# How the Vector engine credits `consumed` in layer A's pair loop when the low half of a weight slot is made by a Pool accumulate DMA

A Trainium2 kernel in raw Bass, reviewed for correctness before it was run.

## The reference

~~~python
import jax, jax.numpy as jnp
from jax import lax
import numpy as np
D_MODEL = 1024
BATCH = 1
SEQ = 512
DEPTH = 2
EXPAND = 2
E_WIDTH = EXPAND * D_MODEL
CONV_W = 3
CHUNK = 128
SG_HEADS = 8
SG_HEAD_DIM = E_WIDTH // SG_HEADS
N_MIXERS = 2
N_A = (DEPTH + 1) // 2
N_B = DEPTH // 2
EPS = 1e-6
kernel_name = "hybrid_shortconv_gmlp_adaln_encoder"
def _rmsnorm(x, g):
    xf = x.astype(jnp.float32)
    y = xf * lax.rsqrt(jnp.mean(xf * xf, axis=-1, keepdims=True) + EPS)
    return (y * g.astype(jnp.float32)).astype(x.dtype)
def _layernorm(x, g, b):
    xf = x.astype(jnp.float32)
    mu = jnp.mean(xf, axis=-1, keepdims=True)
    var = jnp.mean(jnp.square(xf - mu), axis=-1, keepdims=True)
    y = (xf - mu) * lax.rsqrt(var + EPS)
    return (y * g.astype(jnp.float32) + b.astype(jnp.float32)).astype(x.dtype)
def _modulation(c, w_mod, b_mod):
    m = jax.nn.silu(c) @ w_mod + b_mod
    shift, scale, gate = jnp.split(m, 3, axis=-1)
    return shift[:, None, :], scale[:, None, :], gate[:, None, :]
def _short_conv_mixer(h, w_in, w_conv, w_out):
    proj = h @ w_in
    z, bg, cg, xh = jnp.split(proj, 4, axis=-1)
    y = cg * xh
    yp = jnp.pad(y, ((0, 0), (1, 1), (0, 0)))
    y = (yp[:, :-2] * w_conv[:, 0] + yp[:, 1:-1] * w_conv[:, 1]
         + yp[:, 2:] * w_conv[:, 2])
    y = bg * y * jax.nn.silu(z)
    return y @ w_out
def _spatial_gating_mixer(h, w_in, ln_g, ln_b, w_s, b_s, w_out):
    bsz, s, _ = h.shape
    proj = h @ w_in
    z = proj[..., :E_WIDTH]
    uv = jax.nn.gelu(proj[..., E_WIDTH:], approximate=False)
    u, v = jnp.split(uv, 2, axis=-1)
    v = _layernorm(v, ln_g, ln_b)
    vc = v.reshape(bsz, s // CHUNK, CHUNK, SG_HEADS, SG_HEAD_DIM)
    sv = jnp.einsum('gpq,bnqge->bnpge', w_s, vc) + b_s.T[None, None, :, :, None]
    sv = sv.reshape(bsz, s, E_WIDTH)
    y = u * sv * jax.nn.silu(z)
    return y @ w_out
def setup_inputs(seed: int = 0) -> dict:
    key = jax.random.key(seed)
    ks = jax.random.split(key, 16)
    f32 = jnp.float32
    D, E = D_MODEL, E_WIDTH
    x = jax.random.normal(ks[0], (BATCH, SEQ, D), f32)
    c = jax.random.normal(ks[1], (BATCH, D), f32)
    norm_g = 1.0 + 0.05 * jax.random.normal(ks[2], (DEPTH, D), f32)
    w_mod = 0.2 * D ** -0.5 * jax.random.normal(ks[3], (DEPTH, D, 3 * D), f32)
    b_mod = 0.02 * jax.random.normal(ks[4], (DEPTH, 3 * D), f32)
    a_w_in = D ** -0.5 * jax.random.normal(ks[5], (N_A, D, 4 * E), f32)
    a_w_conv = CONV_W ** -0.5 * jax.random.normal(ks[6], (N_A, E, CONV_W), f32)
    a_w_out = E ** -0.5 * jax.random.normal(ks[7], (N_A, E, D), f32)
    b_w_in = D ** -0.5 * jax.random.normal(ks[8], (N_B, D, 3 * E), f32)
    b_ln_g = 1.0 + 0.05 * jax.random.normal(ks[9], (N_B, E), f32)
    b_ln_b = 0.02 * jax.random.normal(ks[10], (N_B, E), f32)
    b_w_s = CHUNK ** -0.5 * jax.random.normal(ks[11], (N_B, SG_HEADS, CHUNK, CHUNK), f32)
    b_b_s = 1.0 + 0.1 * jax.random.normal(ks[12], (N_B, SG_HEADS, CHUNK), f32)
    b_w_out = E ** -0.5 * jax.random.normal(ks[13], (N_B, E, D), f32)
    final_g = 1.0 + 0.05 * jax.random.normal(ks[14], (D,), f32)
    return {"x": x, "c": c, "norm_g": norm_g, "w_mod": w_mod, "b_mod": b_mod,
            "a_w_in": a_w_in, "a_w_conv": a_w_conv, "a_w_out": a_w_out,
            "b_w_in": b_w_in, "b_ln_g": b_ln_g, "b_ln_b": b_ln_b,
            "b_w_s": b_w_s, "b_b_s": b_b_s, "b_w_out": b_w_out,
            "final_g": final_g}
def reference(x, c, norm_g, w_mod, b_mod, a_w_in, a_w_conv, a_w_out,
              b_w_in, b_ln_g, b_ln_b, b_w_s, b_b_s, b_w_out, final_g):
    for i in range(DEPTH):
        shift, scale, gate = _modulation(c, w_mod[i], b_mod[i])
        h = _rmsnorm(x, norm_g[i]) * (1.0 + scale) + shift
        j = i // N_MIXERS
        if i % N_MIXERS == 0:
            y = _short_conv_mixer(h, a_w_in[j], a_w_conv[j], a_w_out[j])
        else:
            y = _spatial_gating_mixer(h, b_w_in[j], b_ln_g[j], b_ln_b[j],
                                      b_w_s[j], b_b_s[j], b_w_out[j])
        x = x + gate * y
    return _rmsnorm(x, final_g)
_drawn_inputs = setup_inputs
def setup_inputs(seed=0):
    import zlib
    import numpy as np
    out = dict(_drawn_inputs(seed))
    spreads = {}
    factors = {'norm_g': 5.288, 'b_mod': 3.064, 'b_ln_g': 45.952, 'b_ln_b': 189.746, 'b_b_s': 23.921}
    for name, (base, spread) in spreads.items():
        noise = np.random.default_rng([zlib.crc32(name.encode()), seed]).standard_normal(out[name].shape)
        drawn = base * np.exp(spread * noise) if base else spread * noise
        out[name] = __import__('jax').numpy.asarray(drawn.astype(out[name].dtype))
    for name, factor in factors.items():
        out[name] = (out[name] * factor).astype(out[name].dtype)
    return out
~~~

## The kernel before

This version failed with a semaphore race:

~~~text
SemaphoreRace: DVE (I-2842) increments semaphore 104:consumed from 32 to 33 and is not ordered after SP (I-3742)'s wait for it >= 32, which can be met by DVE (I-2836) (incremented it to 32) and also by this update: on hardware the wait may pass after either.
~~~

Parts that the change does not touch are left out, as marked.

~~~python
from contextlib import ExitStack
import numpy as np
import concourse.bass as bass
from concourse import mybir
F32 = mybir.dt.float32
F32R = mybir.dt.float32r
ACT = mybir.ActivationFunctionType
ALU = mybir.AluOpType
P = 128
D = 1024
S = 512
E = 2048
KD = D // P
KE = E // P
NCH = S // P
HALF = S // 2
EPS = 1e-6
SLOT = 1024
RING = 4
N_RSQRT = 6
X_STEPS = KD + 2 + 1
SQUARES = KD + 2
SQ_STEPS = 1 + 6 + 2
SQ_START = 5
DIRECT = (3, 5)
FREE = 2
WARM = (15, 3, 12)
WARM_END = 8
LEAD = 3
PAIRS = KE // 2
DPAIRS = KD // 2
W_AOUT = 8 * PAIRS
W_BV = W_AOUT + 4 * DPAIRS
W_BUZ = W_BV + 16
W_BOUT = W_BUZ + 4 * PAIRS
W_END = W_BOUT + 4 * DPAIRS
Q_END = 4 * DPAIRS + 4 * PAIRS + W_END
Q_MINUS_W = Q_END - W_END
START_ORDER = (["s0"] * 4 + [0] + ["s1"] * 4 + [2, 1] + ["s2"] * 4 + [3] + ["s3"] * 4
               + [5, 4, "m0", 6, "m1", 7, "m2", "m3", 8, 9, 10])
S_AT = [[q for q, what in enumerate(START_ORDER) if what == f"s{kp}"] for kp in range(4)]
CUT_ORDER = [what for what in START_ORDER if not isinstance(what, str)]
Q_START = len(START_ORDER)
A_ORDER = ["m0", 0, 1, "m1", 2, 3, "m2", 4, "m3", 5, 6, 7]
A_MOD_AT = [A_ORDER.index(f"m{k}") for k in range(4)]
A_W_AT = [A_ORDER.index(k) for k in range(8)]
A_Q0 = Q_START - len(A_ORDER)
C_NORM = 0
C_BMOD = C_NORM + 2 * KD
C_C = C_BMOD + 6 * KD
C_LNG = C_C + KD
C_LNB = C_LNG + KE
C_FG = C_LNB + KE
C_CONV = C_FG + KD
N_COL = C_CONV + 3 * KE
def build(nc, stream, xt, cols_d, wst_d, bs_d, out):
    ctx = ExitStack()
    with ctx:
        def sb(name, shape, dt=F32):
            return ctx.enter_context(nc.sbuf_tensor(name, shape, dt))
        def sem(name):
            return ctx.enter_context(nc.semaphore(name))
# ... lines 63 to 77 left out
        ssum = sb("ssum", [P, S])
        term = sb("term", [P, 2, P])
        acc = sb("acc", [P, 2, S])
        cols = sb("cols", [P, N_COL])
# ... lines 82 to 93 left out
        pp = [ctx.enter_context(nc.psum_tensor(f"pp{b}", [P, S], F32)) for b in range(4)]
        p_aux = ctx.enter_context(nc.psum_tensor("p_aux", [P, 4, S], F32))
        p_small, p_rstd = p_aux[:, 0, :], p_aux[:, 1, :]
        p_pair = [p_aux[:, 2 + u, :] for u in range(2)]
        landed = [sem(f"landed{j}") for j in range(RING)]
        consumed = sem("consumed")
        hi_cut = sem("hi_cut")
        blocks = sem("blocks")
# ... lines 102 to 131 left out
        ALL = slice(0, S)
# ... lines 133 to 144 left out
        def _(sp):
# ... lines 146 to 150 left out
            with sp.Fori(1, Q_END // RING) as r:
                for j in range(RING):
                    sp.wait_ge(consumed, RING * r + (j - RING + 1))
                    sp.dma_start(raw[:, j, :], stream[RING * r + j, :, :]).then_inc(landed[j], 16)
            for n in range(KD):
# ... lines 156 to 161 left out
        def _(pool):
# ... lines 163 to 175 left out
            for k in range(N_RSQRT):
# ... lines 177 to 196 left out
                if k == 0:
                    with pool.Fori(1, PAIRS) as i:
                        for s in range(8):
                            pool.wait_ge(neg_cut, 8 * i + (s + 1 - 8))
                            pool.sem_inc(lo_begun, 1)
                            pool.dma_start(w_lo[:, (s + LEAD) % 4, :].bitcast(F32), raw[:, (A_Q0 + A_W_AT[s]) % 4, :],
                                           accum_op=ALU.add).then_inc(lo_in[(s + LEAD) % 4], 16)
        @block.scalar
        def _(act):
            for s in free_at_start["act"]:
                act.sem_inc(s, FREE)
            def cut_hi(w, slot, land, first=False):
                act.wait_ge(landed[slot[1]], land)
# ... lines 210 to 350 left out
        def _(pe):
            for s in free_at_start["pe"]:
                pe.sem_inc(s, FREE)
            def unit(out, stationary, rhs_hi, rhs_lo, kts, first, last):
                for n, kt in enumerate(kts):
# ... lines 356 to 367 left out
            def mod_columns(pairs, used, begun=False):
                pe.wait_ge(consumed, used)
                for col, parts in pairs:
                    for n, part in enumerate(parts):
# ... lines 372 to 414 left out
            for kp in range(4):
                w = (0, 1, 3, 4)[kp]
                pe.wait_ge(consumed, START_ORDER.index(w) + 1)
                def part(b, u, n, stationary, moving, start, stop):
                    at = slice(S * n + P * (2 * b + u), S * n + P * (2 * b + u + 1))
# ... lines 420 to 440 left out
                w = (2, 5)[kp // 2]
                pe.wait_ge(consumed, START_ORDER.index(w) + 1)
                for u in range(2):
                    for n in range(2):
# ... lines 445 to 451 left out
            for w in (6, 7):
                pe.wait_ge(consumed, START_ORDER.index(w) + 1)
                for u in range(2):
                    unit(pp[2 + u][:, :], weights(w % 4, u), rows(h_hi), rows(h_lo), range(4 * (w - 6), 4 * (w - 5)),
# ... lines 456 to 459 left out
            with pe.Fori(1, PAIRS) as i:
                for s in range(8):
                    q = A_Q0 - 12 + A_W_AT[s + 8 - LEAD] if s < LEAD else A_Q0 + A_W_AT[s - LEAD]
                    pe.wait_ge(consumed, 12 * i + (q + 1))
                    if s == 0:
                        pe.wait_ge(sz_ready, 2 * i + FREE)
# ... lines 466 to 477 left out
            def out_slot(layer, w0, j, s):
                pe.wait_ge(consumed, 4 * j + (w0 + s + Q_MINUS_W + 1))
                pe.wait_ge(y_cut, KE * layer + 4 * (s + 1) + FREE)
            def out_product(layer, w0, j):
# ... lines 482 to 524 left out
            for half in range(2):
# ... lines 526 to 529 left out
                for s in range(4):
                    pe.wait_ge(consumed, W_BV + s + Q_MINUS_W + 1)
                    for n in range(2):
                        pe.wait_ge(h_cut, KD * (1 + half) + 2 * s + n + 1)
# ... lines 534 to 544 left out
            with pe.Fori(1, 4) as c:
                for s in range(4):
                    pe.wait_ge(consumed, 4 * c + (W_BV + s + Q_MINUS_W + 1))
                    for st in range(NCH):
                        if s == 0:
# ... lines 550 to 555 left out
            with pe.Fori(0, PAIRS) as i:
                for s in range(4):
                    pe.wait_ge(consumed, 4 * i + (W_BUZ + s + Q_MINUS_W + 1))
                    if s == 0:
                        pe.wait_ge(u_gelu, 2 * i + FREE)
                    if s == 2:
                        pe.wait_ge(v_gelu, 16)
                        pe.wait_ge(z_silu, 2 * i + FREE)
                    if s == 3:
                        pe.wait_ge(sv_used, 2 * i + 2)
                        for u in range(2):
                            for n in range(NCH):
                                pe.wait_ge(vn_cut, 4 * i + (n + 1))
                                at = slice(P * n, P * (n + 1))
                                o = p_aux[:, 2 * u + n // 2, 256 * (n % 2):256 * (n % 2 + 1)]
                                pe.matmul(o.rearrange("p (a e) -> p a e", a=2), vn_hi[:, u, at],
                                          ws[:, bass.ds(i, 1), :, :].rearrange("q h a p -> q (h a) p"),
                                          start=True, stop=False)
                                mm = pe.matmul(o[:, 0:P], vn_lo[:, u, at],
                                               ws[:, bass.ds(i, 1), 0, :].rearrange("q h p -> q (h p)"),
                                               start=False, stop=True)
                            mm.then_inc(sv_done, 1)
                    for u in range(2):
                        unit(pp[2 * (1 - s // 2) + u][:, :], weights(s, u), rows(h_hi), rows(h_lo),
                             range(4 * (s % 2), 4 * (s % 2) + 4), s % 2 == 0, s % 2 == 1).then_inc(blocks, 1)
            pe.wait_ge(u_gelu, KE + FREE)
            with pe.Fori(0, DPAIRS - 1) as j:
                out_product(1, W_BOUT, j)
            pe.wait_ge(z_silu, KE + FREE)
            pe.wait_ge(sv_used, 2 + KE)
            last_out_product(1, W_BOUT)
            half_sums(1, 1)
            keep_clock(WARM_END)
            broadcast(p_half[1][:, 0:HALF], 6, slice(HALF, S))
        @block.vector
        def _(dve):
            for s in free_at_start["dve"]:
                dve.sem_inc(s, FREE)
            dve.sem_inc(x_updated, 1)
            at = [0]
            def step(ins):
                ins.then_inc(dve_step, 1)
                at[0] = at[0] + 1
                return at[0]
            def after(n):
                dve.wait_ge(dve_step, n)
            def loop(start, end, steps, body):
                base = at[0]
                with dve.Fori(start, end) as i:
                    at[0] = i * steps + (base - start * steps)
                    body(i)
                at[0] = base + (end - start) * steps
            def f32(ap):
                return ap.bitcast(F32)
            def cut_lo(n, slot):
                dve.wait_ge(hi_cut, n)
                dve.tensor_tensor(w_lo[:, slot[0], :], raw[:, slot[1], :], f32(w_hi[:, slot[0], :]),
                                  ALU.subtract).then_inc(consumed, 1)
            def cut_lo_start(w):
                cut_lo(CUT_ORDER.index(w) + 1, (w % 4, START_ORDER.index(w) % 4))
            def cut_lo_late(n, s):
                w = s + LEAD
                cut_lo(4 * n + (w + 1), (w % 4, w % 4))
            start_at = [None, 0]
            def start_tile(kp, kt):
                q, n = S_AT[kp][kt // 2], kt % 2
                a, w = acc[:, kp % 2, :], raw[:, q % 4, S * n:S * (n + 1)]
                if n == 0:
                    dve.wait_ge(landed[q % 4], q_round(q))
                if kt:
                    dve.wait_ge(*start_at)
                    ins = dve.scalar_tensor_tensor(out=a, in0=w, scalar=silu_c[:, kt:kt + 1], in1=a,
                                                   op0=ALU.mult, op1=ALU.add)
                else:
                    ins = dve.tensor_scalar(a, w, silu_c[:, kt:kt + 1], None, ALU.mult)
                if n == 0:
                    start_at[:] = dve_step, step(ins)
                else:
                    ins.then_inc(consumed, 1)
                    start_at[:] = consumed, q + 1
            def release(n):
                dve.wait_ge(direct_done, n + 1)
                dve.sem_inc(consumed, 1)
            def start_tiles(kp, *kts):
                for kt in kts:
                    start_tile(kp, kt)
            def mod_slot(rq, land, half, buf, used, wait_acc=None):
                dve.wait_ge(landed[rq], land)
                if wait_acc is not None:
                    dve.wait_ge(acc_used, wait_acc)
                if half:
                    dve.wait_ge(consumed, used)
                for n in range(4):
                    kt = 4 * half + n
                    w = raw[:, rq, 256 * n:256 * (n + 1)]
                    a = acc[:, buf, 0:256]
                    if kt == 0:
                        ins = dve.tensor_scalar(a, w, silu_c[:, kt:kt + 1], None, ALU.mult)
                    else:
                        if n:
                            after(at[0])
                        ins = dve.scalar_tensor_tensor(out=a, in0=w, scalar=silu_c[:, kt:kt + 1], in1=a,
                                                       op0=ALU.mult, op1=ALU.add)
                    if n < 3:
                        step(ins)
                    else:
                        ins.then_inc(consumed, 1)
            def add_squares(layer, ready, n, src, where):
                dve.wait_ge(sq_ready, ready + (KD + SQUARES * layer))
                dve.wait_ge(sq_added, n + (SQ_START + SQ_STEPS * layer))
                dve.tensor_tensor(ssum[:, where], ssum[:, where], src, ALU.add).then_inc(sq_added, 1)
            def rsqrt(k, src, scale, n):
                dve.tensor_scalar(variance[:, 0:n], src, scale, EPS, ALU.mult, ALU.add).then_inc(var_ready, 1)
            def diagonals(k, n, first):
                dve.wait_ge(power_ready, k)
                for st in range(n):
                    ins = dve.tensor_scalar(work[:, 0, P * (first + st):P * (first + st + 1)], ident[:, :],
                                            rstd[:, st:st + 1], None, ALU.mult)
                    if st < n - 1:
                        step(ins)
                ins.then_inc(diag_ready, 1)
            def scale_pair(kp, scale, where):
                for k in (2 * kp, 2 * kp + 1):
                    dve.tensor_tensor(tmp[:, k % 4, where], x[:, k, where], scale, ALU.mult).then_inc(h_scaled, 1)
            def cut_h_pair(done, kp, where):
                for k in (2 * kp, 2 * kp + 1):
                    cut_h_tile(done, k, where)
            def cut_h_tile(done, k, where):
                dve.wait_ge(h_hi_cut, done + k + 1)
                dve.tensor_tensor(h_lo[:, k, where], tmp[:, k % 4, where], f32(h_hi[:, k, where]),
                                  ALU.subtract).then_inc(h_cut, 1)
            for n, k in enumerate((2, 4, 6, 7)):
                dve.wait_ge(sq_ready, k + 1)
                if n:
                    dve.wait_ge(sq_added, n)
                dve.tensor_tensor(ssum[:, :], ssum[:, :] if n else x_squared(0), x_squared(k),
                                  ALU.add).then_inc(sq_added, 1)
            dve.wait_ge(sc_ready, 1)
            start_tiles(0, 0)
            dve.wait_ge(sq_odd, 2)
            dve.wait_ge(sq_added, 4)
            dve.tensor_tensor(ssum[:, :], ssum[:, :], work[:, 0, :], ALU.add).then_inc(sq_added, 1)
            start_tiles(0, 1)
            dve.wait_ge(stat_sum, 1)
            rsqrt(1, p_rstd[:, 0:NCH], 1.0 / D, NCH)
            start_tiles(0, 2, 4)
            dve.wait_ge(power_ready, 1)
            for st in range(2, 4):
                ins = dve.tensor_scalar(work[:, 0, P * st:P * (st + 1)], ident[:, :], rstd[:, st:st + 1], None,
                                        ALU.mult)
            ins.then_inc(diag_ready, 1)
            start_tiles(0, 6)
            for n in range(len(DIRECT)):
                release(n)
            start_tiles(0, 7)
            dve.wait_ge(rstd_bc, 1)
            scale_pair(0, p_rstd[:, :], ALL)
            for kp in range(4):
                if kp == 2:
                    cut_lo_start(3)
                dve.wait_ge(acc_used, kp + 1)
                k = 2 * kp
                n = step(dve.scalar_tensor_tensor(out=amp[:, k:k + 2], in0=p_small[:, 4 * kp:4 * kp + 2], scalar=1.0,
                                                  in1=cols[:, C_BMOD + KD + k:C_BMOD + KD + k + 2],
                                                  op0=ALU.add, op1=ALU.add))
                m = step(dve.tensor_tensor(mod[:, k:k + 2], p_small[:, 4 * kp + 2:4 * kp + 4],
                                           cols[:, C_BMOD + k:C_BMOD + k + 2], ALU.add))
                after(m)
                dve.tensor_tensor(amp[:, k:k + 2], amp[:, k:k + 2], cols[:, C_NORM + k:C_NORM + k + 2],
                                  ALU.mult).then_inc(amp_ready, 1)
                if kp != 2:
                    cut_lo_start((0, 1, 3, 4)[kp])
                if kp < 3:
                    start_tiles(kp + 1, *((0, 1) if kp in (0, 2) else (0,)))
                cut_h_tile(0, 2 * kp, ALL)
                if kp < 3:
                    start_tiles(kp + 1, *((2, 3) if kp in (0, 2) else (1, 2, 3)))
                if kp < 3:
                    start_tiles(kp + 1, 4, 5, 6, 7)
                if kp % 2 == 0:
                    cut_lo_start((2, 5)[kp // 2])
            def group_slot(i, k):
                if isinstance(i, int):
                    q = START_ORDER.index(f"m{k}")
                    mod_slot(q % 4, q_round(q), k % 2, k // 2, q, 4 if k % 2 == 0 else None)
                else:
                    q = A_Q0 + A_MOD_AT[k]
                    mod_slot(q % 4, 48 * i + q_round(q), k % 2, k // 2, 12 * i + q,
                             2 * i + (3 + k // 2) if k % 2 == 0 else None)
            def convolve(i, u, n, t):
                w = cols[:, bass.ds(2 * i + (C_CONV + KE * t + u), 1)]
                if t == 1:
                    dve.wait_ge(xh_used, 2 * i + (u + 1))
                    return step(dve.tensor_scalar(work[:, u, :], tmp[:, 2 + u, :], w, None, ALU.mult))
                after(n)
                to, fro = ((1, S), (0, S - 1)) if t == 0 else ((0, S - 1), (1, S))
                return step(dve.scalar_tensor_tensor(out=work[:, u, to[0]:to[1]], in0=tmp[:, 2 + u, fro[0]:fro[1]],
                                                     scalar=w, in1=work[:, u, to[0]:to[1]],
                                                     op0=ALU.mult, op1=ALU.add))
            def layer_a(i):
                first = isinstance(i, int)
                def cut(s):
                    if first:
                        cut_lo_start(s + LEAD)
                    else:
                        dve.wait_ge(lo_in[(s + LEAD) % 4], 32 * i + (16 * (s // 4 + 1) - 32))
                        dve.sem_inc(consumed, 1)
                if not first:
                    group_slot(i, 0)
                    cut(0)
                    cut(1)
                    group_slot(i, 1)
                    cut(2)
                    cut(3)
                    group_slot(i, 2)
                else:
                    group_slot(i, 0)
                    cut(3)
                    group_slot(i, 1)
                for u in range(2):
                    dve.wait_ge(cg_ready, 2 * i + (u + 1))
                    dve.wait_ge(blocks, 16 * i + (FREE + (10 if first else 6 + u + 1)))
                    dve.tensor_tensor(tmp[:, 2 + u, :], tmp[:, 2 + u, :], pp[2 + u][:, :],
                                      ALU.mult).then_inc(xh_used, 1)
                cut(4)
                n = [convolve(i, u, None, 1) for u in range(2)]
                n = [convolve(i, u, n[u], 0) for u in range(2)]
                n = [convolve(i, u, n[u], 2) for u in range(2)]
                if first:
                    group_slot(i, 2)
                group_slot(i, 3)
                cut(5)
                cut(6)
                for u in range(2):
                    after(n[u])
                    dve.wait_ge(sz_ready, 2 * i + (FREE + u + 1))
                    n[u] = step(dve.tensor_tensor(work[:, u, :], work[:, u, :], tmp[:, u, :], ALU.mult))
                cut(7)
                for u in range(2):
                    after(n[u])
                    dve.wait_ge(blocks, 16 * i + (FREE + 14 + u + 1))
                    dve.tensor_tensor(work[:, u, :], work[:, u, :], pp[2 + u][:, :], ALU.mult).then_inc(bg_used, 1)
                cut_y(i, bg_used, 2 * i + FREE)
                dve.wait_ge(acc_used, 2 * i + 6)
                step(dve.tensor_tensor(mod[:, bass.ds(4 * i + 16, 4)], p_small[:, 0:4],
                                       cols[:, bass.ds(4 * i + (C_BMOD + 16), 4)], ALU.add))
            def cut_y(i, made, base):
                n = []
                for u in range(2):
                    dve.wait_ge(made, base + (u + 1))
                    n.append(step(dve.tensor_scalar(y_hi[:, bass.ds(2 * i + u, 1), :], work[:, u, :], 1.0, None,
                                                    ALU.mult)))
                for u in range(2):
                    after(n[u])
                    dve.tensor_tensor(y_lo[:, bass.ds(2 * i + u, 1), :], work[:, u, :],
                                      f32(y_hi[:, bass.ds(2 * i + u, 1), :]), ALU.subtract).then_inc(y_cut, 1)
            layer_a(0)
            loop(1, PAIRS, 4 * 3 + 3 * 2 + 2 + 2 + 1, layer_a)
            def gate(layer, k):
                c = 3 * KD * layer + 2 * KD
                return mod[:, bass.ds(k + c, 1)] if not isinstance(k, int) else mod[:, c + k:c + k + 1]
            def update_x(layer, j):
                for u in range(2):
                    w = (W_AOUT, W_BOUT)[layer]
                    dve.wait_ge(blocks, 8 * j + (FREE + 2 * w + 6 + u + 1))
                    xa = x[:, bass.ds(2 * j + u, 1), :]
                    dve.scalar_tensor_tensor(out=xa, in0=pp[2 * layer + u][:, :], scalar=gate(layer, 2 * j + u), in1=xa,
                                             op0=ALU.mult, op1=ALU.add).then_inc(x_updated, 1)
                for u in range(2):
                    add_squares(layer, 2 * j + (u + 1), 2 * j + (u + 1), tmp[:, 2 + u, :], ALL)
            def update_half(layer, half):
                w = (W_AOUT, W_BOUT)[layer]
                for u in range(2):
                    if half == 0:
                        dve.wait_ge(half_done, 4 * layer + u + 1)
                    else:
                        dve.wait_ge(blocks, 8 * (DPAIRS - 1) + FREE + 2 * w + 6 + u + 1)
                    xa = x[:, 6 + u, halves[half]]
                    dve.scalar_tensor_tensor(out=xa, in0=pp[last_bank(layer, half) + u][:, 0:HALF],
                                             scalar=gate(layer, 6 + u), in1=xa,
                                             op0=ALU.mult, op1=ALU.add).then_inc(x_updated, 1)
                    if u == 0 and layer == 1:
                        add_half(layer, half)
            def add_half(layer, half):
                add_squares(layer, 6 + 2 * half + 1, 6 + half + 1, work[:, 1, 0:HALF], halves[half])
            def start_rstd(k, half):
                dve.wait_ge(stat_sum, k if k < 4 else k - 1)
                rsqrt(k, p_half[half][:, 0:2], 1.0 / D, 2)
            dve.wait_ge(ws_hi_cut, 1)
            dve.tensor_tensor(ws[:, :, 1, :], rs_bc[:, :].rearrange("q (h p) -> q h p", p=P), f32(ws[:, :, 0, :]),
                              ALU.subtract).then_inc(ws_cut, 1)
            after(at[0])
            dve.scalar_tensor_tensor(
                out=amp[:, KD:2 * KD], in0=mod[:, 4 * KD:5 * KD], scalar=1.0,
                in1=cols[:, C_NORM + KD:C_NORM + 2 * KD], op0=ALU.add, op1=ALU.mult)
            with dve.Fori(0, DPAIRS - 1) as j:
                for s in range(4):
                    cut_lo_late(j + W_AOUT // 4, s)
                update_x(0, j)
            n = W_AOUT // 4 + DPAIRS - 1
            cut_lo_late(n, 0)
            update_half(0, 0)
            add_half(0, 0)
            start_rstd(2, 0)
            cut_lo_late(n, 1)
            diagonals(2, 2, 0)
            cut_lo_late(n, 2)
            dve.wait_ge(rstd_bc, 2)
            half0, half1 = (p_half[half][:, 0:HALF] for half in range(2))
            scale_pair(0, half0, halves[0])
            scale_pair(1, half0, halves[0])
            cut_h_pair(KD, 0, halves[0])
            dve.wait_ge(h_cut, KD + 2)
            scale_pair(2, half0, halves[0])
            cut_lo_late(n, 3)
            cut_h_pair(KD, 1, halves[0])
            update_half(0, 1)
            dve.wait_ge(h_cut, KD + 4)
            scale_pair(3, half0, halves[0])
            add_half(0, 1)
            cut_h_pair(KD, 2, halves[0])
            start_rstd(3, 1)
            cut_lo_late(W_BV // 4, 0)
            diagonals(3, 2, 2)
            cut_h_pair(KD, 3, halves[0])
            dve.wait_ge(rstd_bc, 3)
            scale_pair(0, half1, halves[1])
            scale_pair(1, half1, halves[1])
            for kp in range(4):
                cut_h_pair(2 * KD, kp, halves[1])
                if kp < 2:
                    dve.wait_ge(h_cut, 2 * KD + 2 * kp + 2)
                    scale_pair(kp + 2, half1, halves[1])
                if kp == 2:
                    cut_lo_late(W_BV // 4, 1)
            def v_parts(c, sts):
                n = {}
                for st in sts:
                    dve.wait_ge(v_gelu, 4 * c + (st + 1))
                    step(dve.bn_stats(bstat[:, st, bass.ds(c, 1), :], tmp[:, st, :]))
                    n[st] = step(dve.tensor_scalar(y_hi[:, bass.ds(4 * c, 4), P * st:P * (st + 1)],
                                                   tmp[:, st, :].rearrange("p (m e) -> p m e", e=P), 1.0, None,
                                                   ALU.mult))
                    if st > sts[0]:
                        v_low(c, st - 1, n)
                v_low(c, sts[-1], n)
            def v_low(c, st, n):
                after(n[st])
                dve.tensor_tensor(y_lo[:, bass.ds(4 * c, 4), P * st:P * (st + 1)],
                                  tmp[:, st, :].rearrange("p (m e) -> p m e", e=P),
                                  f32(y_hi[:, bass.ds(4 * c, 4), P * st:P * (st + 1)]),
                                  ALU.subtract).then_inc(v_cut, 1)
            def layer_b_v(c):
                for s in range(4):
                    cut_lo_late(c + W_BV // 4, s)
                v_parts(c, range(NCH))
            v_parts(0, range(2))
            for s in range(2, 4):
                cut_lo_late(W_BV // 4, s)
            v_parts(0, range(2, NCH))
            loop(1, 4, 2 * NCH, layer_b_v)
            for st in range(NCH):
                step(dve.bn_aggr(mv[:, st, :], bstat[:, st, :, :]))
            after(at[0])
            rsqrt(4, mv[:, :, 1], 1.0, NCH)
            dve.wait_ge(power_ready, 4)
            after(step(dve.tensor_copy(ln_rstd[:, :], rstd[:, :])))
            dve.wait_ge(bs_in, 16)
            dve.wait_ge(sv_used, 2)
            def layer_b_uz(i):
                cut_lo_late(i + W_BUZ // 4, 0)
                dve.wait_ge(v_cut, 16 + FREE)
                dve.wait_ge(sv_done, 2 * i + FREE)
                dve.wait_ge(y_cut, 2 * i + (KE + FREE))
                vt = work[:, :, :].rearrange("p a (b e) -> p a b e", e=P)
                n, k = [], []
                for st in range(NCH):
                    src_hi, src_lo = (a[:, bass.ds(2 * i, 2), P * st:P * (st + 1)] for a in (y_hi, y_lo))
                    n.append(step(dve.scalar_tensor_tensor(out=vt[:, :, st, :], in0=f32(src_hi),
                                                           scalar=mv[:, st, 0:1], in1=f32(src_lo),
                                                           op0=ALU.subtract, op1=ALU.add)))
                for st in range(NCH):
                    after(n[st])
                    k.append(step(dve.tensor_scalar(vn_hi[:, :, P * st:P * (st + 1)], vt[:, :, st, :],
                                                    ln_rstd[:, st:st + 1], None, ALU.mult)))
                cut_lo_late(i + W_BUZ // 4, 1)
                for st in range(NCH):
                    after(k[st])
                    dve.scalar_tensor_tensor(out=vn_lo[:, :, P * st:P * (st + 1)], in0=vt[:, :, st, :],
                                             scalar=ln_rstd[:, st:st + 1],
                                             in1=f32(vn_hi[:, :, P * st:P * (st + 1)]),
                                             op0=ALU.mult, op1=ALU.subtract).then_inc(vn_cut, 1)
                n = []
                for u in range(2):
                    n.append(step(dve.scalar_tensor_tensor(
                        out=term[:, u, :], in0=rs_bc[:, bass.ds(P * i, P)],
                        scalar=cols[:, bass.ds(2 * i + (C_LNB + u), 1)], in1=bs_bc[:, bass.ds(P * i, P)],
                        op0=ALU.mult, op1=ALU.add)))
                cut_lo_late(i + W_BUZ // 4, 2)
                dve.wait_ge(vn_cut, 4 * i + 4)
                mixed = [p_aux[:, 2 * u:2 * u + 2, :].rearrange("p b (n a e) -> p (b n) a e", a=2, e=P) for u in range(2)]
                gain = [cols[:, bass.ds(2 * i + (C_LNG + u), 1)] for u in range(2)]
                out = [work[:, u, :].rearrange("p (b e) -> p b e", e=P) for u in range(2)]
                for u in range(2):
                    dve.wait_ge(sv_done, 2 * i + (FREE + u + 1))
                    after(n[u])
                    tb = term[:, u, :].unsqueeze(1).broadcast_to([P, NCH, P])
                    n[u] = step(dve.scalar_tensor_tensor(out=out[u], in0=mixed[u][:, :, 0, :], scalar=gain[u], in1=tb,
                                                         op0=ALU.mult, op1=ALU.add))
# ... lines 965 to 979 left out
            loop(0, PAIRS, 4 + 4 + 2 + 2 + 2 + 2 + 2, layer_b_uz)
            dve.sem_inc(x_updated, 1)
            with dve.Fori(0, DPAIRS - 1) as j:
                for s in range(4):
# ... lines 984 to 1035 left out
def kernel(x, c, norm_g, w_mod, b_mod, a_w_in, a_w_conv, a_w_out, b_w_in, b_ln_g, b_ln_b, b_w_s, b_b_s, b_w_out,
# ... lines 1037 to 1051 left out
    args = [nc.dram_tensor(f"in_{n}", v.shape, F32, kind="ExternalInput").ap() for n, v in arrays.items()]
    out = nc.dram_tensor("out_t", (P, KD, S), F32, kind="ExternalOutput").ap()
# ... lines 1054 to 1057 left out
~~~

## The change

In layer A's loop the low half of each weight slot is produced by a Pool accumulate DMA, and the Vector engine only has to pass the slot on by raising `consumed`. The bare `sem_inc` there is handled by the sequencer and can run ahead of the preceding Vector instruction's own increment of `consumed`. The change attaches the credit to a tiny Vector instruction, a two-element memset of `term`, which is idle until layer B. Every credit of `consumed` in the loop then comes from the engine in program order, so each wait is met by exactly one increment.

~~~diff
--- before.py
+++ after.py
@@ -758,9 +758,9 @@
                     if first:
                         cut_lo_start(s + LEAD)
                     else:
                         dve.wait_ge(lo_in[(s + LEAD) % 4], 32 * i + (16 * (s // 4 + 1) - 32))
-                        dve.sem_inc(consumed, 1)
+                        dve.memset(term[:, 0, 0:2], 0.0).then_inc(consumed, 1)
                 if not first:
                     group_slot(i, 0)
                     cut(0)
                     cut(1)
~~~

## The check

The check is the build for the chip, then a run in the instruction-level simulator with its race detector on. The run must end, and the outputs must be finite and agree with the reference within bounds. The ways it can end:

A. it passes
B. a data race: two accesses to the same memory (SBUF, PSUM or DRAM) that nothing orders, a PSUM bank conflict among them
C. a semaphore race: a wait that different increments can meet, or an increment or clear that is not ordered with a wait and can change what the wait sees
D. deadlock or hang: instructions wait on each other for ever, whether the build finds the cycle, the simulator stops, or the run times out
E. NaN or inf turns up in an output or on the way
F. wrong values: finite, but they differ from the reference by more than the check allows
G. a read of memory that was never written or still holds another tile's data, or an access out of bounds
H. the build refuses the kernel: no space, an operand or instruction that the hardware rules do not allow, or a check of the builder such as low-precision accumulation
I. the chip stops the program with an error

## The review, before the run

**The old fault.** `START_ORDER` has 31 entries, so `consumed` stands at 31 after `layer_a(0)`. In trip 1, `group_slot(i, 0)` ends with an engine increment to 32, and `cut(0)` then raises it to 33. The reported 32-to-33 pair is therefore the `scalar_tensor_tensor` in `mod_slot` followed by `dve.sem_inc(consumed, 1)`. The Trainium skill's PSUM page says a sequencer instruction does not wait for earlier engine work to complete, which matches the report.

**Is the semaphore race cured?** It should be at this place. The prologue already has consecutive engine increments of `consumed` with no proof of completion between them. Tile 7 of `start_tiles(1, 4, 5, 6, 7)` raises it to 9, then `cut_lo_start(2)` raises it to 10 after a wait on `hi_cut` alone. Those ran before the reported place without complaint. The memset is an engine instruction and joins that order.

**Counts.** Each loop trip still gives four credits from `group_slot` and eight from `cut`, twelve in all. That matches `12 * i` in the PE waits and in `group_slot`. The `dve_step` count is unaffected, because the memset does not call `step`; the trip total of `4 * 3 + 3 * 2 + 2 + 2 + 1` still holds.

**Handover of `w_lo`.** The DMA raises `lo_in`, the Vector engine waits for it, and the memset issued behind that wait raises `consumed` for PE and SP. For i=1, s=0 the threshold is 16, and for s=4 on the same semaphore it is 32. This is sound.

**`term` across layers.** The shown uses are Vector writes and reads in `layer_b_uz`, long after layer A. The steps and waits between order the last memset before them. The value 0.0 is overwritten before `term` is read, so numerics do not change. The omitted lines could hold another use, though the name and shape suggest none.

**Build.** This is an fp32 SBUF memset of `[128, 2]` starting at partition 0, in bounds. Nothing in it looks refusable.

**`term[:, 0, 0:2]` within one trip.** This deserves the least trust. All eight `cut` calls write the same eight bytes per partition. `cut(0)` and `cut(1)` are adjacent, with only `dve.wait_ge(lo_in[(s + LEAD) % 4], ...)` between them.

Does that wait imply the first memset is complete? The s=1 DMA reads stream slot q=33, whose load needs `consumed >= 30`. Its `w_lo` slot 0 was last used for w=8 (q=28), which PE takes at `consumed >= 29`. The first memset raises `consumed` from 32 to 33. Nothing shown behind the second memset's wait depends on it.

The same holds for `cut(2)` and `cut(3)`: slot q=36 needs 33, while the memset for s=2 gives 36. By contrast, `mod_slot` with `half` set waits for `consumed >= 34`, which orders `cut(1)` before `cut(2)`. Memsets s and s+4 are ordered through PE's reuse of the slot.

So two Vector writes to the same bytes have no semaphore between them. Elsewhere this kernel does not rely on Vector program order for memory. It waits on `h_cut` before `scale_pair(2, ...)` only so that its own earlier reads of `tmp` are done. It waits on `y_cut` at the top of `layer_b_uz` for its own reads of `work`. Such waits cost time in a tuned kernel, which suggests the detector wants same-engine conflicts ordered by a semaphore. The skill's VectorE page likewise says the pipeline drain does not make a same-engine read-after-write safe, though it says nothing of write after write. No shown pair of Vector instructions writes the same bytes back to back unguarded and is accepted.

If the detector takes same-engine writes as ordered, this suspicion closes and the change probably passes. Distinct columns per `s` would have avoided the question.

**Residual.** The Pool accumulate path after trip 1's first credit has not been seen to run under the detector, so a later race there is possible.

Chances: A 32%, B 53%, C 7%, D 2%, E 1%, F 2%, G 1%, H 2%, I 0%.

Forecast: B

## The result

The version failed with a data race.

~~~text
RaceCondition: Single-core race (core 0)
WRITE(term) without proper synchronization with prior op WRITE(term) which is DVE instruction #105, but this WRITE is only synchronized with DVE instructions through #103.
Prior Instruction I-2842 : DVE Memset wait:S[lo_in3]>=R[DVE_tmp_2839] out=[dt.float32@term_set:[[256, 128], [1, 2]]] mode=Const constant=0  update:S[consumed]++1
Current Instruction I-2844 : DVE Memset wait:S[lo_in0]>=R[DVE_tmp_2839] out=[dt.float32@term_set:[[256, 128], [1, 2]]] mode=Const constant=0  update:S[consumed]++1
~~~

## The repair

A later version passed the same check. Against the failing version:

~~~diff
--- before.py
+++ after.py
@@ -753,19 +753,19 @@
                                                      scalar=w, in1=work[:, u, to[0]:to[1]],
                                                      op0=ALU.mult, op1=ALU.add))
             def layer_a(i):
                 first = isinstance(i, int)
                 def cut(s):
                     if first:
                         cut_lo_start(s + LEAD)
                     else:
                         dve.wait_ge(lo_in[(s + LEAD) % 4], 32 * i + (16 * (s // 4 + 1) - 32))
-                        dve.memset(term[:, 0, 0:2], 0.0).then_inc(consumed, 1)
+                        dve.engine_nop().then_inc(consumed, 1)
                 if not first:
                     group_slot(i, 0)
                     cut(0)
                     cut(1)
                     group_slot(i, 1)
                     cut(2)
                     cut(3)
                     group_slot(i, 2)
                 else:
~~~

## Why

The change gave all eight `cut` calls of a loop trip the same target: `dve.memset(term[:, 0, 0:2], 0.0).then_inc(consumed, 1)`. The bytes are only a pretext for issuing an engine instruction, but they are real writes. Two of them with nothing ordering them are a conflict.

**Which pair the tool caught.** The message names two DVE memsets, the first waiting on `lo_in3` and the second on `lo_in0`. The wait is on `lo_in[(s + LEAD) % 4]` with `LEAD = 3`, so index 3 is s = 0 or 4, and index 0 is s = 1 or 5. Of these, only s = 0 and s = 1 stand next to each other in `layer_a`:

- `group_slot(i, 0)`
- `cut(0)`
- `cut(1)`

In a loop trip `cut(4)` and `cut(5)` have the convolution and `group_slot(i, 3)` between them. The number I-2842 also agrees: before the change it was the update from 32 to 33. In trip 1 that is `cut(0)`, because the prologue leaves `consumed` at 31 and `group_slot(i, 0)` raises it to 32.

**What orders them.** The second memset waits only for the s = 1 accumulate. That DMA depends on stream slot 33 having been loaded, and SP's wait for that load is `consumed >= 30`. Its `w_lo` slot 0 last held w = 8, which sits at q = 28, so PE takes it at `consumed >= 29`. The first memset raises `consumed` from 32 to 33. No shown link of that chain needs 33.

**The arithmetic of the message.** The tool says the current write is synchronized with DVE instructions "through #103", while the prior write is #105. That fits the code. In `mod_slot` the last `scalar_tensor_tensor` waits, through `after(at[0])`, for the third one. If the third is #103, the last is #104 and the first memset is #105. The numbers are an inference from adjacency; the tool prints only #103 and #105. The checker does not take program order on the Vector engine as ordering two writes to the same bytes.

**The repair.** One line differs: `dve.engine_nop().then_inc(consumed, 1)`. It names no memory, so there is no write of `term` to race with. The skill's VectorE page says an `ENGINE_NOP` reaches the engine, unlike a sequencer-only instruction, so the credit still comes from the engine behind the preceding increment. The later version passed the whole check, so the original semaphore race is gone as well. This is a cure: the write served no purpose, since `layer_b_uz` sets `term` before using it, and the repair removes the write without hiding anything.

**What is not settled.** The run stopped at the first pair. By the same arithmetic `cut(2)`/`cut(3)` look unordered, and `cut(5)`/`cut(6)` too: slot 41 needs `consumed >= 38`, while the s = 5 memset gives 41. Neither was reached. Whether the memset version would have been free of the semaphore race to the end was not run. Distinct columns of `term` for each `s` might also have removed the conflict within a trip; not run.

## On a chip

Probably only the checker objects. On the shown lines, both memsets write 0.0 to the same bytes, and `layer_b_uz` overwrites `term` before reading it, so either order leaves the same result. This rests on the code: the skill's VectorE page reports stale same-engine reads after writes without a semaphore, but says nothing of two writes.

## The review in hindsight

The forecast was right, and it named the very pair the tool printed. The deciding step was to ask "Does that wait imply the first memset is complete?" and to answer it with numbers: the load needs 30, the `w_lo` slot needs 29, and the memset gives 33. The second support was the reading of the existing waits on `h_cut` and `y_cut` as evidence that the detector wants a semaphore even between instructions of one engine.

There is a small gap. The review lists the adjacent pairs `cut(0)`/`cut(1)` and `cut(2)`/`cut(3)` but not `cut(5)` followed directly by `cut(6)`, which the same arithmetic leaves open. It did not affect the result.

The review was also correct to separate the two questions. That the memset sits in engine order for `consumed` did not make its memory write ordered.

## What to carry to other kernels

When an instruction is added only to carry a semaphore increment, treat its dummy output as a real buffer: list every other read and write of those bytes and find the wait or explicit drain that orders each pair. In this checker, program order on the Vector engine did not order two writes to the same bytes, even of the same constant. An engine no-op carries the increment through the engine without touching memory, and that version passed.
